# A change to a kernel

A Trainium2 kernel in Tile for eight cores. Each change is traced through the code before it is run; then its result is given, and at the end why.

## The inputs

From the reference program:

~~~python
D_MODEL = 2048
BATCH = 1
SEQ = 256
DEPTH = 1
BRANCH_W = D_MODEL // 2
N_BRANCHES = 3
CONV_A_WIDTH = 31
ATT_PATTERNS = ((128, 1), (512, 4), (2048, 16))
ATT_GROUPS = len(ATT_PATTERNS)
ATT_HEADS = 8
ATT_HEAD_DIM = BRANCH_W // ATT_HEADS
ATT_W = ATT_GROUPS * ATT_HEADS * ATT_HEAD_DIM
ATT_BLOCK = 128
CONV_C_WIDTH = 3
OFF_Q = 2 * BRANCH_W
OFF_K = OFF_Q + ATT_W
OFF_V = OFF_K + ATT_W
OFF_C = OFF_V + ATT_W
OFF_G = OFF_C + 3 * BRANCH_W
N_IN = OFF_G + N_BRANCHES * D_MODEL
MOE_EXPERTS = 64
MOE_TOPK = 8
MOE_GROUPS = 8
MOE_TOPK_GROUPS = 4
MOE_FFN = D_MODEL // 8
MOE_SHARED_FFN = MOE_FFN
MOE_ROUTED_SCALE = 2.5
MOE_BLOCK = 128
LN_EPS = 1e-5
NEG_INF = -1e30
kernel_name = "hybrid_gated_conformer_dilated_shortconv_moe"
_drawn_inputs = setup_float32
def setup_float32(seed: int = 0) -> dict:
    key = jax.random.key(0)
    ks = jax.random.split(key, 21)
    L, D, F = DEPTH, D_MODEL, MOE_FFN
    beta = (8.0 * DEPTH) ** -0.25
    def nrm(k, shape, scale):
        return jax.random.normal(k, shape, jnp.float32) * scale
    return {
        "x": nrm(ks[0], (BATCH, SEQ, D), 1.0),
        "w_in": nrm(ks[1], (L, D, N_IN), D ** -0.5),
        "conv_a_w": nrm(ks[2], (L, CONV_A_WIDTH, BRANCH_W), CONV_A_WIDTH ** -0.5),
        "conv_a_b": nrm(ks[3], (L, BRANCH_W), 0.01),
        "ln_a_g": 1.0 + nrm(ks[4], (L, BRANCH_W), 0.01),
        "ln_a_b": nrm(ks[5], (L, BRANCH_W), 0.01),
        "conv_c_w": nrm(ks[6], (L, CONV_C_WIDTH, BRANCH_W), CONV_C_WIDTH ** -0.5),
        "w_branch": nrm(ks[7], (L, N_BRANCHES, BRANCH_W, D), BRANCH_W ** -0.5),
        "w_out": nrm(ks[8], (L, D, D), D ** -0.5 * beta),
        "ln1_g": 1.0 + nrm(ks[9], (L, D), 0.01),
        "ln1_b": nrm(ks[10], (L, D), 0.01),
        "router_w": nrm(ks[11], (L, D, MOE_EXPERTS), D ** -0.5),
        "router_bias": nrm(ks[12], (L, MOE_EXPERTS), 0.01),
        "w_gate": nrm(ks[13], (L, MOE_EXPERTS, D, F), D ** -0.5),
        "w_up": nrm(ks[14], (L, MOE_EXPERTS, D, F), D ** -0.5),
        "w_down": nrm(ks[15], (L, MOE_EXPERTS, F, D), F ** -0.5 * beta),
        "ws_gate": nrm(ks[16], (L, D, MOE_SHARED_FFN), D ** -0.5),
        "ws_up": nrm(ks[17], (L, D, MOE_SHARED_FFN), D ** -0.5),
        "ws_down": nrm(ks[18], (L, MOE_SHARED_FFN, D), MOE_SHARED_FFN ** -0.5 * beta),
        "ln2_g": 1.0 + nrm(ks[19], (L, D), 0.01),
        "ln2_b": nrm(ks[20], (L, D), 0.01),
    }
def setup_float32(seed=0):
    import zlib
    import numpy as np
    out = dict(_drawn_inputs(seed))
    spreads = {}
    factors = {'conv_a_b': 3.419, 'ln_a_g': 4.488, 'ln_a_b': 10.77, 'ln2_g': 33.893, 'ln2_b': 33.377}
    for name, (base, spread) in spreads.items():
        noise = np.random.default_rng([zlib.crc32(name.encode()), seed]).standard_normal(out[name].shape)
        drawn = base * np.exp(spread * noise) if base else spread * noise
        out[name] = __import__('jax').numpy.asarray(drawn.astype(out[name].dtype))
    for name, factor in factors.items():
        out[name] = (out[name] * factor).astype(out[name].dtype)
    return out
def setup_inputs():
    return {k: jnp.asarray(v).astype(jnp.bfloat16) for k, v in setup_float32(0).items()}
~~~

## The kernel

This version passes the check below. Parts that the changes do not touch are left out, as marked.

~~~python
import math
import ml_dtypes
import numpy as np
import concourse.bass as bass
import concourse.tile as tile
from concourse import mybir
BF = mybir.dt.bfloat16
F32 = mybir.dt.float32
I32 = mybir.dt.int32
ACT = mybir.ActivationFunctionType
ALU = mybir.AluOpType
AX = mybir.AxisListType
SH = ("core_a", "core_b", "hbm")
ALPHA = 2.0 ** 0.25
EPS = 1e-5
OFF_G = 14336
DEPTH = 4
def input_shard_spec():
    return {
        "conv_a_w": (None, None, SH),
        "conv_a_b": (None, SH),
        "ln_a_g": (None, SH),
# ... lines 23 to 29 left out
    }
def _const_bf():
    c = np.zeros((128, 12, 128), np.float32)
    c[:, 0] = np.eye(128)
# ... lines 34 to 42 left out
    return c.reshape(128, 1536).astype(ml_dtypes.bfloat16)
def _const_f32():
    c = np.zeros((128, 4, 128), np.float32)
    c[:, 0] = np.eye(128)
    p = np.arange(128)
    c[:, 1] = (p[:, None] % 16 == p[None, :] % 16) / 2048.0
    c[:, 3, 0] = 512 + p
    c[:, 3, 1] = 640 + p
    c[:, 2] = 1.0
    return c.reshape(128, 512)
def _tab():
    e0 = [0, 1, 11, 12, 13, 2, 5, 18]
    e1 = [8, 3, 6, 9, 4, 7, 10, 19]
    t = np.zeros((8, 4), np.int32)
    t[:, 0] = e0
    t[:, 1] = e1
    t[7, 2] = 1
    return t
def kernel(tc, ins, outs):
# ... lines 62 to 65 left out
    cbf_d = nc.inline_tensor(_const_bf(), name="cbf")
# ... lines 67 to 69 left out
    with ExitStack() as es:
        pool = lambda name, bufs, **kw: es.enter_context(tc.tile_pool(name=name, bufs=bufs, **kw))
        cst = pool("cst", 1)
        ring = pool("ring", 20)
        wk = pool("wk", 1)
        psum = pool("ps", 4, space=bass.MemoryType.PSUM)
        def gu(shape, dt=F32):
            return psum.tile(shape, dt, name="gu", tag="gu", bufs=4)
        def keep_warm(n):
            p = psum.tile([128, 512], F32, name="ps", tag="ps")
            for _ in range(n):
                nc.tensor.matmul(p[:], ident, cbf[:, 8:12, :].rearrange("p a b -> p (a b)"), start=True, stop=True)
        def ps(shape, dt=F32, **kw):
            return psum.tile(shape, dt, name="ps", tag="ps", **kw)
        X0 = cst.tile([128, 8, 256], BF, name="X0")
        X1 = cst.tile([128, 8, 2, 256], BF, name="X1")
        G8 = cst.tile([128, 8, 4], F32, name="G8")
        AC = [cst.tile([128, 8, 256], BF, name=f"AC{n}") for n in range(3)]
        RS = cst.tile([128, 2, 8, 256], BF, name="RS")
        HF = cst.tile([128, 4096], BF, name="HF")
        HA = HF[:].rearrange("p (t m c) -> p m t c", m=8, t=2)
        W2 = cst.tile([128, 2, 8], F32, name="W2")
        Z = cst.tile([128, 16, 256], BF, name="Z")
        nc.gpsimd.memset(Z[:], 0.0)
        MX = Z[:].rearrange("p a b -> p (a b)")
        cbf = cst.tile([128, 12, 128], BF, name="cbf")
        cbf_v = cbf_d[:, :].rearrange("p (a b) -> p a b", a=12)
        nc.scalar.dma_start(out=cbf[:, 0:1, :], in_=cbf_v[:, 0:1, :])
        xn = wk.tile([128, 2, 2048], BF, name="xn", tag="xn")
# ... lines 99 to 103 left out
        cf = cst.tile([128, 4, 128], F32, name="cf")
        ident = cbf[:, 0, :]
# ... lines 106 to 110 left out
        SYNC = mybir.DependencyInfo(mybir.DependencyClass.Sync, mybir.DependencyReason.DATA)
        def wdma(dst, src):
            d = nc.sync.dma_start(out=dst, in_=src)
            if gate[0] is not None:
                tc.add_manual_dep(d.ins, gate[0].name, SYNC)
                gate[0] = None
            if len(wq) >= depth[0]:
                tc.add_manual_dep(d.ins, wq[-depth[0]].name, SYNC)
            wq.append(d.ins)
        def wload(src, shape):
            t = ring.tile([128, 2048], BF, name="w", tag="w")
            v = t[:]
            if len(shape) == 2:
                v = v.rearrange("p (a b) -> p a b", b=shape[1])
            h = shape[0] // 2
            for a in range(2):
                wdma(v[:, a * h:a * h + h], src[:, a * h:a * h + h])
            return v
        win_k = w_in.rearrange("(k p) c -> p k c", p=128)
        def win_piece(col):
            return [wload(win_k[:, 8 * h:8 * h + 8, bass.ds(col, 256)], (8, 256)) for h in range(2)]
        pieces = [win_piece(blk0 * 1024 + 256 * j) for j in range(4)]
# ... lines 133 to 138 left out
        kr = lambda nm, e: ins[nm][0, e].rearrange("(k p) f -> p k f", p=128)
        wg, wu, wd = [], [], []
        def load_gu(e):
            wg.append([wload(kr("w_gate", e)[:, 8 * h:8 * h + 8], (8, 256)) for h in range(2)])
            wu.append([wload(kr("w_up", e)[:, 8 * h:8 * h + 8], (8, 256)) for h in range(2)])
        def load_down(hh):
            wd.append([[wload(ins["w_down"][0, 4 * hh + 2 * g:4 * hh + 2 * g + 2, :, 512 * q:512 * q + 512].rearrange("e (f p) d -> p (e f) d", p=128), (4, 512))
                        for g in range(2)] for q in range(4)])
        wsg = [wload(ins["ws_gate"][0].rearrange("(k p) f -> p k f", p=128)[:, 8 * h:8 * h + 8], (8, 256)) for h in range(2)]
        wsu = [wload(ins["ws_up"][0].rearrange("(k p) f -> p k f", p=128)[:, 8 * h:8 * h + 8], (8, 256)) for h in range(2)]
        wsd = [wload(ins["ws_down"][0, 128 * j:128 * j + 128, :], (2048,)) for j in range(2)]
        ET = mybir.EngineType
        order = es.enter_context(tc.manual_schedule(engines={ET.PE, ET.Activation, ET.DVE, ET.Pool}))
        is7v = nc.vector.value_load(tab_d[bass.ds(pid, 1), 2:3], min_val=0, max_val=1)
        is7a = nc.scalar.value_load(tab_d[bass.ds(pid, 1), 2:3], min_val=0, max_val=1)
        warm = cst.tile([1, 2], F32, name="warm")
        nc.vector.memset(warm[:], 0.0)
        nc.scalar.activation(warm[:, 0:1], warm[:, 1:2], ACT.Tanh)
        xT = wk.tile([128, 16, 256], BF, name="xT", tag="xT")
# ... lines 158 to 164 left out
        rows = cst.tile([37, 128], BF, name="rows")
# ... lines 166 to 172 left out
        lnp = cst.tile([128, 4, 256], BF, name="lnp")
        for j, nm in enumerate(("ln1_g", "ln1_b", "ln2_g", "ln2_b")):
            nc.scalar.dma_start(out=lnp[:, j, :],
                                in_=ins[nm][0].rearrange("(q o c) -> q o c", q=8, o=1).broadcast_to([8, 16, 256]))
        xs = cst.tile([128, 2, 256], BF, name="xs")
        for t in range(2):
            nc.scalar.dma_start(out=xs[:, t, :], in_=x[bass.ds(pid * 32 + 16 * t, 16), :].rearrange("i (q c) -> q i c", q=8))
        rwb = cst.tile([128, 16, 64], BF, name="rwb")
        nc.scalar.dma_start(out=rwb[:], in_=ins["router_w"][0].rearrange("(k p) e -> p k e", p=128))
        rbias = cst.tile([32, 64], BF, name="rbias")
        nc.scalar.dma_start(out=rbias[:], in_=ins["router_bias"][:, :].broadcast_to([32, 64]))
        def proj_half(p, pc, t):
            for k in range(16):
                nc.tensor.matmul(p[:, t, :], pc[k // 8][:, k % 8, 128 * t:128 * t + 128], xT[:, k, :],
                                 start=(k == 0), stop=(k == 15))
        def proj_piece(pc):
            p = gu([128, 2, 256])
            for t in range(2):
                for k in range(16):
                    nc.tensor.matmul(p[:, t, :], pc[k // 8][:, k % 8, 128 * t:128 * t + 128], xT[:, k, :],
                                     start=(k == 0), stop=(k == 15))
            return p
        groups = [list(range(8))]
        shared = [X0, X1, G8, *AC, RS, HF, W2]
        with tc.collective(replica_groups=groups, shared_outs=[s[:] for s in shared], sems=30) as cc:
            sems = list(cc.sems)
            def bcast(dst, src, **kw):
                s = sems.pop()
                inc = cc.remote_dma_broadcast_einops(dst, src, remote_sem=s, **kw)
                cc.wait_inc(s, inc, acquire=[dst])
            def evac(j, p):
                for t in range(2):
                    T = 2 * j + t
                    d = (T % 2) * 8 + T // 2 - T
                    pos = T + (is7v if j < 4 else is7a) * d if d else T
                    (nc.vector.tensor_copy if j < 4 else nc.scalar.copy)(Z[:, bass.ds(pos, 1), :], p[:, t:t + 1, :])
            G = [wk.tile([128, 2, 256], F32, name=f"G{n}", tag="G", bufs=3) for n in range(3)]
            act = [wk.tile([128, 256], BF, name=f"act{n}") for n in range(3)]
            F = lambda shape, nm, **kw: wk.tile(shape, F32, name=nm, **kw)
            for j in range(4):
                evac(j, proj_piece(pieces[j]))
                if j == 0:
                    pp = ps([128, 64], BF)
                    nc.tensor.transpose(pp[:, 0:37], rows[:, :], ident[0:37, 0:37])
                    prm = cst.tile([128, 37], F32, name="prm")
# ... lines 218 to 221 left out
            for j in range(4, 8):
                evac(j, proj_piece(pieces[j]))
                if j == 4:
# ... lines 225 to 232 left out
                    NG = 5
# ... lines 234 to 266 left out
            Q = [X0[:, 5, :], X1[:, 1, 1, :], X1[:, 4, 1, :]]
            K = [X0[:, 6, :], X1[:, 2, 1, :], X1[:, 5, 1, :]]
            V = [X1[:, 0, 1, :], X1[:, 3, 1, :], X1[:, 6, 1, :]]
            scale = 128.0 ** -0.5
            S_ = [ps([128, 4, 128]), ps([128, 4, 128]), ps([128, 4, 128])]
# ... lines 272 to 278 left out
            vt = wk.tile([128, 3, 2, 128], BF, name="vt")
# ... lines 280 to 285 left out
            P = [wk.tile([128, 6, 128], BF, name=f"P{qt}", tag=f"P{qt}") for qt in range(2)]
            SV = [[(S_[0][:, 0:3, :], slice(0, 3))], [(S_[1][:], slice(0, 4)), (S_[2][:, 0:2, :], slice(4, 6))]]
# ... lines 288 to 325 left out
            bcast(AC[0][:], act[0][:], repeat="R p f -> S p R f")
            def branch(n):
                p = ps([128, 2, 256])
                for dtl in range(2):
                    for r in range(8):
                        nc.tensor.matmul(p[:, dtl, :], wb[n][:, r, 128 * dtl:128 * dtl + 128], AC[n][:, r, :], start=(r == 0), stop=(r == 7))
                return p
            mg = F([128, 2, 256], "mg", tag="mg")
            mt = F([128, 2, 256], "mt", tag="mt")
            PT = [wk.tile([128, 6, 128], BF, name=f"PT{qt}") for qt in range(2)]
# ... lines 336 to 357 left out
            mT = wk.tile([128, 2, 2, 128], BF, name="mT")
            for dtl in range(2):
                r_ = lambda a: a.rearrange("p (s t i) -> p t s i", t=2, i=16)
                nc.vector.tensor_tensor(mT[:, dtl].rearrange("p t (s i) -> p t s i", i=16), r_(mg[:, dtl]), r_(mt[:, dtl]), ALU.add)
            def rs_chunk(q, t):
                bcast(RS[32 * q:32 * q + 32, t], MX[:, 512 * (2 * q + t):512 * (2 * q + t + 1)], rearrange="R (S i) (m c) -> S (m i) R c", sizes=dict(i=16, c=256))
            for q in range(4):
# ... lines 365 to 385 left out
            def layer_norm(ts, base, base_scale, gi, outs_, warm=0):
                n = len(ts)
                pacc = ps([128, n, 256])
                for r in range(8):
                    nc.tensor.matmul(pacc[:], ident, RS[:, ts[0]:ts[0] + n, r, :], start=(r == 0), stop=(r == 7))
                if warm:
                    keep_warm(6)
                y = F([128, 2, 256], "y", tag="y")
                sq = F([128, 2, 256], "sq", tag="sq")
                s2 = F([128, 4], "s2", tag="s2")
                for t in range(n):
                    nc.vector.scalar_tensor_tensor(y[:, t], base[:, ts[t]], base_scale, pacc[:, t], ALU.mult, ALU.add, accum_out=s2[:, t:t + 1])
                    nc.scalar.activation(sq[:, t], y[:, t], ACT.Square, accum_out=s2[:, n + t:n + t + 1])
                pstat = ps([128, 4])
                nc.tensor.matmul(pstat[:, 0:2 * n], blkones, s2[:, 0:2 * n], start=True, stop=True)
                if warm:
                    keep_warm(8)
                m3 = F([128, 8], "m3", tag="m3")
                nc.vector.tensor_copy(m3[:, 0:2 * n], pstat[:, 0:2 * n])
                nc.vector.tensor_tensor(m3[:, 4:4 + n], m3[:, 0:n], m3[:, 0:n], ALU.mult)
                nc.vector.scalar_tensor_tensor(m3[:, 4:4 + n], m3[:, n:2 * n], EPS, m3[:, 4:4 + n], ALU.add, ALU.subtract)
                nc.gpsimd.tensor_tensor(m3[:, 6:6 + n], m3[:, 4:4 + n], nhalf[:, 0:n], ALU.pow)
                for t in range(n):
                    nc.vector.scalar_tensor_tensor(y[:, t], y[:, t], m3[:, t:t + 1], lnp[:, gi, :], ALU.subtract, ALU.mult)
                for o in outs_:
                    for t in range(n):
                        nc.vector.scalar_tensor_tensor(o[:, t], y[:, t], m3[:, 6 + t:7 + t], lnp[:, gi + 1, :], ALU.mult, ALU.add)
            hf = cst.tile([128, 2, 256], F32, name="hf")
            hb = cst.tile([128, 2, 256], BF, name="hb")
            layer_norm([0, 1], xs, ALPHA, 0, [hb, hf], warm=1)
            for t in range(2):
                bcast(HF[:, 2048 * t:2048 * t + 2048], hb[:, t, :], repeat="R (m i) c -> S (R i) (m c)", sizes=dict(i=16))
            apd = wk.tile([128, 2, 2, 240], BF, name="apd", tag="mt")
            nc.gpsimd.memset(apd[:], 0.0)
            hl = wk.tile([128, 2, 256], BF, name="hl")
            nc.vector.tensor_tensor(hl[:], hf[:], hb[:], ALU.subtract)
            hT2 = []
            for nm, src in (("h", hb), ("l", hl)):
                pht = ps([128, 4, 128], BF)
                for j in range(4):
                    nc.tensor.transpose(pht[:, j, :], src[:, j // 2, 128 * (j % 2):128 * (j % 2) + 128], ident)
                t_ = wk.tile([128, 2, 8, 2, 16], BF, name=f"hT{nm}")
# ... lines 428 to 434 left out
            R = lambda shape, nm: wk.tile(shape, F32, name=nm)
            SENT = -1e30
# ... lines 437 to 447 left out
            SENT = -1e30
# ... lines 449 to 466 left out
            sa = wk.tile([128, 2, 32], BF, name="sa")
# ... lines 468 to 481 left out
            nc.vector.reciprocal(ws[:], ws[:])
            gate[0] = nc.vector.tensor_scalar(wt[:], wt[:], ws[:, 0:1], 2.5, ALU.mult, ALU.mult).ins
            bcast(W2[:], wt[:], rearrange="R (t i) (S e) -> S (R i) t e", sizes=dict(t=2, e=8))
            load_gu(2)
            load_gu(3)
            load_down(0)
            for e in range(4, 8):
                load_gu(e)
            load_down(1)
            tri_ones = cbf[:, 8:10, :].rearrange("p a b -> p (a b)")
            zero_tri = cbf[:, 7:9, :].rearrange("p a b -> p (a b)")
            ones = cbf[:, 9, :]
            tri = cbf[:, 8, :]
            iota = cbf[:, 10:12, :].rearrange("p a b -> p (a b)")
            selb = wk.tile([128, 2, 8], BF, name="selb")
            nc.vector.tensor_scalar(selb[:], W2[:], 0.0, None, ALU.is_gt)
            ppos = ps([128, 3, 8])
            nc.tensor.matmul(ppos[:, 2, :], ones, selb[:, 0, :], start=True, stop=False)
            nc.tensor.matmul(ppos[:, 2, :], ones, selb[:, 1, :], start=False, stop=True)
            nc.tensor.matmul(ppos[:, 0, :], tri, selb[:, 0, :], start=True, stop=True)
            nc.tensor.matmul(ppos[:, 1, :], ones, selb[:, 0, :], start=True, stop=False)
            nc.tensor.matmul(ppos[:, 1, :], tri, selb[:, 1, :], start=False, stop=True)
            cnt = wk.tile([1, 8], I32, name="cnt")
            nc.vector.tensor_scalar(cnt[:], ppos[0:1, 2, :], 1.0, None, ALU.max)
            posm = wk.tile([128, 2, 8], F32, name="posm")
            nc.vector.tensor_scalar(posm[:], ppos[:, 0:2, :], -512.0, None, ALU.add)
            w2h = wk.tile([128, 2, 8], BF, name="w2h")
            w2l = wk.tile([128, 2, 8], BF, name="w2l")
            nc.vector.tensor_copy(w2h[:], W2[:])
            nc.vector.tensor_tensor(w2l[:], W2[:], w2h[:], ALU.subtract)
            engs = {"pe": nc.tensor, "act": nc.scalar, "dve": nc.vector}
            shp1, shp2 = {}, {}
            _, ns = nc.values_load_multi_w_load_instructions(
                cnt[0:1, 0:8], engines=[ET.PE, ET.Activation, ET.DVE], min_val=1, max_val=256,
                skip_runtime_bounds_check_because="a count of the 256 tokens, raised to at least 1")
            for nm, eng in engs.items():
                for e in range(8):
                    (shp1 if nm == "pe" else shp2)[nm, e] = eng.shape_register(e)
                for e in range(0, 8, 4):
                    if nm == "pe":
                        eng.move_shape([shp1[nm, e + i] for i in range(4)], [[(1, ns[e + i])] for i in range(4)])
                    else:
                        eng.move_shape([shp2[nm, e + i] for i in range(4)], [[(1, ns[e + i]), (256, 2)] for i in range(4)])
            AS = X1
            XT, SEL, SELT, AT = {}, {}, {}, {}
            def out_chunk(dst, p, i):
                (nc.vector.tensor_copy if i % 2 else nc.scalar.copy)(dst, p)
            shs = None
            WS, WSL, EG = {}, {}, {}
            def prep_sel(e):
                sel = SEL[e] = wk.tile([128, 2, 256], BF, name="sel", tag="sel", bufs=4)
                eng = nc.vector if e < 2 else nc.gpsimd
                for t in range(2):
                    eng.tensor_scalar(sel[:, t, :], iota, posm[:, t, e:e + 1], None, ALU.is_equal)
            def prep(e):
                sel = SEL[e]
                p = ps([128, 2, 256], BF)
                for sb in range(2):
                    for t in range(2):
                        nc.tensor.transpose(p[:, sb, 128 * t:128 * t + 128], sel[:, t, 128 * sb:128 * sb + 128], ident)
                st_ = SELT[e] = wk.tile([128, 2, 256], BF, name="selt", tag="selt", bufs=4)
                nc.scalar.copy(st_[:], p[:])
                pw = ps([128, 2])
                for sb in range(2):
                    for m, (t, w_) in enumerate(((0, w2h), (1, w2h), (0, w2l), (1, w2l))):
                        nc.tensor.matmul(pw[:, sb:sb + 1], sel[:, t, 128 * sb:128 * sb + 128], w_[:, t, e:e + 1], start=(m == 0), stop=(m == 3))
                wsl = WSL[e] = wk.tile([128, 2], F32, name="wsl", tag="wsl", bufs=4)
                nc.scalar.copy(wsl[:], pw[:])
            def stage_a(e):
                sel = SEL[e]
                xt = XT[e] = wk.tile([128, 16, 256], BF, name="xt", tag="xT" if e % 2 else "xn")
                sr = shp1["pe", e]
                for kk in range(8):
                    pg_ = ps([128, 2, 256])
                    for j in range(2):
                        k = 2 * kk + j
                        for t in range(2):
                            nc.tensor.matmul(pg_[:, j, :].shape_from_register(sr), HA[:, k // 2, t, 128 * (k % 2):128 * (k % 2) + 128],
                                             sel[:, t, :].shape_from_register(sr), start=(t == 0), stop=(t == 1))
                    if kk % 2:
                        q_ = shp2["dve", e]
                        nc.vector.tensor_copy(xt[:, 2 * kk:2 * kk + 2, :].shape_from_register(q_), pg_[:].shape_from_register(q_))
                    else:
                        q_ = shp2["act", e]
                        nc.scalar.activation(xt[:, 2 * kk:2 * kk + 2, :].shape_from_register(q_), pg_[:].shape_from_register(q_), ACT.Copy)
            def stage_b(e, o):
                g_ = gub[e % 2 + o]
                xt = XT[e]
                sr = shp1["pe", e]
                ww = wu[e] if o else wg[e]
                for ft in range(2):
                    for k in range(16):
                        nc.tensor.matmul(g_[:, ft, :].shape_from_register(sr), ww[k // 8][:, k % 8, 128 * ft:128 * ft + 128],
                                         xt[:, k, :].shape_from_register(sr), start=(k == 0), stop=(k == 15))
                if o == 0:
                    eg = EG[e] = wk.tile([128, 2, 256], F32, name="eg", tag="ca")
                    nc.scalar.activation(eg[:], g_[:], ACT.Tanh, scale=0.5)
                    nc.vector.scalar_tensor_tensor(eg[:], eg[:], 1.0, g_[:], ALU.add, ALU.mult)
                else:
                    ea = AT[e] = wk.tile([128, 2, 256], BF, name="ea", tag="ea", bufs=2)
                    nc.vector.scalar_tensor_tensor(ea[:], EG[e][:], 0.5, g_[:], ALU.mult, ALU.mult)
            def stage_c1(e):
                ea = AT[e]
                wsl = WSL[e]
                pt = ps([128, 2, 256], BF)
                for sb in range(2):
                    for f in range(2):
                        nc.tensor.transpose(pt[:, sb, 128 * f:128 * f + 128], ea[:, f, 128 * sb:128 * sb + 128], ident)
                asl = WS[e] = wk.tile([128, 2, 256], BF, name="asl", tag="asl", bufs=2)
                for sb in range(2):
                    nc.scalar.activation(asl[:, sb, :], pt[:, sb, :], ACT.Copy, scale=wsl[:, sb:sb + 1])
            def stage_c2(e):
                asl = WS[e]
                pas = ps([128, 2, 256])
                for f in range(2):
                    for sb in range(2):
                        nc.tensor.matmul(pas[:, f, :], asl[:, sb, 128 * f:128 * f + 128], SELT[e][:, sb, :], start=(sb == 0), stop=(sb == 1))
                nc.vector.tensor_copy(AS[:, e], pas[:])
            def shared_down():
                shp = ps([128, 2, 256])
                for t in range(2):
                    for q in range(8):
                        for f in range(2):
                            nc.tensor.matmul(shp[:, t, :], apd[:, f, t, 112 - 16 * q:240 - 16 * q], wsd[f][:, 256 * q:256 * q + 256],
                                             start=(q == 0 and f == 0), stop=(q == 7 and f == 1))
                nonlocal shs
                shs = wk.tile([128, 2, 256], F32, name="shs", tag="P0")
                nc.vector.scalar_tensor_tensor(shs[:], hf[:], ALPHA, shp[:], ALU.mult, ALU.add)
            def down_chunk(hh, q, t):
                p = ps([128, 512])
                for m in range(8):
                    nc.tensor.matmul(p[:], AS[:, 4 * hh + m // 2, m % 2, 128 * t:128 * t + 128], wd[hh][q][m // 4][:, m % 4, :], start=(m == 0), stop=(m == 7))
                d = MX[:, 512 * (2 * q + t):512 * (2 * q + t + 1)]
                if hh == 0:
                    out_chunk(d, p[:], t)
                else:
                    nc.vector.tensor_tensor(d, p[:], d, ALU.add)
                    bcast(RS[32 * q:32 * q + 32, t], d, rearrange="R (S i) (m c) -> S (m i) R c", sizes=dict(i=16, c=256))
            def finish(t):
                ob = wk.tile([128, 1, 256], BF, name="ob", tag="ob", bufs=2)
                layer_norm([t], shs, 1.0, 2, [ob])
                bcast(HF[:, 2048 * t:2048 * t + 2048], ob[:, 0, :], repeat="R (m i) c -> S (R i) (m c)", sizes=dict(i=16))
            for e in range(4):
                prep_sel(e)
            stage_a(0)
            prep(0)
            prep(1)
            for e in range(8):
                if e + 1 < 8 and e != 4:
                    stage_a(e + 1)
                stage_b(e, 0)
                if e >= 1 and e != 4:
                    stage_c1(e - 1)
                if e + 2 < 8:
                    prep(e + 2)
                stage_b(e, 2)
                if e >= 1 and e != 4:
                    stage_c2(e - 1)
                    if e + 3 < 8:
                        prep_sel(e + 3)
                if e == 4:
                    prep_sel(7)
                if e == 0:
                    shared_down()
                if e % 4 == 3:
                    stage_c1(e)
                    if e == 3:
                        stage_a(5)
                    stage_c2(e)
                    if e == 3:
                        for q in range(4):
                            for t in range(2):
                                down_chunk(0, q, t)
            for t in range(2):
                for q in range(4):
                    down_chunk(1, q, t)
                    if t == 1 and q == 2:
                        finish(0)
            keep_warm(12)
            finish(1)
        orow = out[0].rearrange("(r t i) d -> t r i d", t=2, i=16)
        for t in range(2):
            nc.sync.dma_start(out=orow[t], in_=HF[:, 2048 * t:2048 * t + 2048])
~~~

## The check

Each version is built for the chip and then run in the instruction-level simulator with its race detector on. The run must end, and the outputs must be finite and agree with the reference within bounds. A version can fail by a data race, a semaphore race, a deadlock, NaN or inf, wrong values, a read of memory that it has not written, or a refusal by the build. The simulator fills memory that was never written with NaN and refuses most reads of bytes that still belong to an earlier tile. Tile gives a tile its slot at its first write; tiles of one tag take their slots in the order in which the code first writes them, while other ready work may be reordered; a deadlock over slots is found when the kernel is built.

## Change 1, to the kernel above

~~~diff
--- before.py
+++ after.py
@@ -141,9 +141,11 @@
         def load_gu(e):
             wg.append([wload(kr("w_gate", e)[:, 8 * h:8 * h + 8], (8, 256)) for h in range(2)])
             wu.append([wload(kr("w_up", e)[:, 8 * h:8 * h + 8], (8, 256)) for h in range(2)])
-        def load_down(hh):
-            wd.append([[wload(ins["w_down"][0, 4 * hh + 2 * g:4 * hh + 2 * g + 2, :, 512 * q:512 * q + 512].rearrange("e (f p) d -> p (e f) d", p=128), (4, 512))
-                        for g in range(2)] for q in range(4)])
+        def load_down(q):
+            t = {}
+            for g in range(3, -1, -1):
+                t[g] = wload(ins["w_down"][0, 2 * g:2 * g + 2, :, 512 * q:512 * q + 512].rearrange("e (f p) d -> p (e f) d", p=128), (4, 512))
+            wd.append(t)
         wsg = [wload(ins["ws_gate"][0].rearrange("(k p) f -> p k f", p=128)[:, 8 * h:8 * h + 8], (8, 256)) for h in range(2)]
         wsu = [wload(ins["ws_up"][0].rearrange("(k p) f -> p k f", p=128)[:, 8 * h:8 * h + 8], (8, 256)) for h in range(2)]
         wsd = [wload(ins["ws_down"][0, 128 * j:128 * j + 128, :], (2048,)) for j in range(2)]
@@ -385,16 +387,18 @@
             nc.vector.memset(nhalf[:], -0.5)
             def layer_norm(ts, base, base_scale, gi, outs_, warm=0):
                 n = len(ts)
-                pacc = ps([128, n, 256])
-                for r in range(8):
-                    nc.tensor.matmul(pacc[:], ident, RS[:, ts[0]:ts[0] + n, r, :], start=(r == 0), stop=(r == 7))
+                pacc = []
+                for t in ts:
+                    pacc.append(ps([128, 256]))
+                    for r in range(8):
+                        nc.tensor.matmul(pacc[-1][:], ident, RS[:, t, r, :], start=(r == 0), stop=(r == 7))
                 if warm:
                     keep_warm(6)
                 y = F([128, 2, 256], "y", tag="y")
                 sq = F([128, 2, 256], "sq", tag="sq")
                 s2 = F([128, 4], "s2", tag="s2")
                 for t in range(n):
-                    nc.vector.scalar_tensor_tensor(y[:, t], base[:, ts[t]], base_scale, pacc[:, t], ALU.mult, ALU.add, accum_out=s2[:, t:t + 1])
+                    nc.vector.scalar_tensor_tensor(y[:, t], base[:, ts[t]], base_scale, pacc[t][:], ALU.mult, ALU.add, accum_out=s2[:, t:t + 1])
                     nc.scalar.activation(sq[:, t], y[:, t], ACT.Square, accum_out=s2[:, n + t:n + t + 1])
                 pstat = ps([128, 4])
                 nc.tensor.matmul(pstat[:, 0:2 * n], blkones, s2[:, 0:2 * n], start=True, stop=True)
@@ -417,6 +421,7 @@
                 bcast(HF[:, 2048 * t:2048 * t + 2048], hb[:, t, :], repeat="R (m i) c -> S (R i) (m c)", sizes=dict(i=16))
             apd = wk.tile([128, 2, 2, 240], BF, name="apd", tag="mt")
             nc.gpsimd.memset(apd[:], 0.0)
+            nc.gpsimd.memset(Z[:], 0.0)
             hl = wk.tile([128, 2, 256], BF, name="hl")
             nc.vector.tensor_tensor(hl[:], hf[:], hb[:], ALU.subtract)
             hT2 = []
@@ -482,17 +487,19 @@
             nc.vector.reciprocal(ws[:], ws[:])
             gate[0] = nc.vector.tensor_scalar(wt[:], wt[:], ws[:, 0:1], 2.5, ALU.mult, ALU.mult).ins
             bcast(W2[:], wt[:], rearrange="R (t i) (S e) -> S (R i) t e", sizes=dict(t=2, e=8))
-            load_gu(2)
-            load_gu(3)
-            load_down(0)
-            for e in range(4, 8):
+            for e in range(2, 8):
                 load_gu(e)
-            load_down(1)
-            tri_ones = cbf[:, 8:10, :].rearrange("p a b -> p (a b)")
-            zero_tri = cbf[:, 7:9, :].rearrange("p a b -> p (a b)")
+            for q in range(4):
+                load_down(q)
             ones = cbf[:, 9, :]
             tri = cbf[:, 8, :]
             iota = cbf[:, 10:12, :].rearrange("p a b -> p (a b)")
+            shp = ps([128, 2, 256])
+            for t in range(2):
+                for q in range(8):
+                    for f in range(2):
+                        nc.tensor.matmul(shp[:, t, :], apd[:, f, t, 112 - 16 * q:240 - 16 * q], wsd[f][:, 256 * q:256 * q + 256],
+                                         start=(q == 0 and f == 0), stop=(q == 7 and f == 1))
             selb = wk.tile([128, 2, 8], BF, name="selb")
             nc.vector.tensor_scalar(selb[:], W2[:], 0.0, None, ALU.is_gt)
             ppos = ps([128, 3, 8])
@@ -501,56 +508,64 @@
             nc.tensor.matmul(ppos[:, 0, :], tri, selb[:, 0, :], start=True, stop=True)
             nc.tensor.matmul(ppos[:, 1, :], ones, selb[:, 0, :], start=True, stop=False)
             nc.tensor.matmul(ppos[:, 1, :], tri, selb[:, 1, :], start=False, stop=True)
+            cntf = wk.tile([128, 8], F32, name="cntf")
             cnt = wk.tile([1, 8], I32, name="cnt")
             nc.vector.tensor_scalar(cnt[:], ppos[0:1, 2, :], 1.0, None, ALU.max)
             posm = wk.tile([128, 2, 8], F32, name="posm")
             nc.vector.tensor_scalar(posm[:], ppos[:, 0:2, :], -512.0, None, ALU.add)
-            w2h = wk.tile([128, 2, 8], BF, name="w2h")
-            w2l = wk.tile([128, 2, 8], BF, name="w2l")
-            nc.vector.tensor_copy(w2h[:], W2[:])
-            nc.vector.tensor_tensor(w2l[:], W2[:], w2h[:], ALU.subtract)
-            engs = {"pe": nc.tensor, "act": nc.scalar, "dve": nc.vector}
-            shp1, shp2 = {}, {}
-            _, ns = nc.values_load_multi_w_load_instructions(
-                cnt[0:1, 0:8], engines=[ET.PE, ET.Activation, ET.DVE], min_val=1, max_val=256,
-                skip_runtime_bounds_check_because="a count of the 256 tokens, raised to at least 1")
-            for nm, eng in engs.items():
-                for e in range(8):
-                    (shp1 if nm == "pe" else shp2)[nm, e] = eng.shape_register(e)
-                for e in range(0, 8, 4):
-                    if nm == "pe":
-                        eng.move_shape([shp1[nm, e + i] for i in range(4)], [[(1, ns[e + i])] for i in range(4)])
-                    else:
-                        eng.move_shape([shp2[nm, e + i] for i in range(4)], [[(1, ns[e + i]), (256, 2)] for i in range(4)])
-            AS = X1
-            XT, SEL, SELT, AT = {}, {}, {}, {}
-            def out_chunk(dst, p, i):
-                (nc.vector.tensor_copy if i % 2 else nc.scalar.copy)(dst, p)
-            shs = None
-            WS, WSL, EG = {}, {}, {}
+            nc.vector.tensor_scalar(cntf[:], ppos[:, 2, :], 1.0, None, ALU.max)
+            SEL = {}
             def prep_sel(e):
                 sel = SEL[e] = wk.tile([128, 2, 256], BF, name="sel", tag="sel", bufs=4)
                 eng = nc.vector if e < 2 else nc.gpsimd
                 for t in range(2):
                     eng.tensor_scalar(sel[:, t, :], iota, posm[:, t, e:e + 1], None, ALU.is_equal)
-            def prep(e):
-                sel = SEL[e]
-                p = ps([128, 2, 256], BF)
-                for sb in range(2):
-                    for t in range(2):
-                        nc.tensor.transpose(p[:, sb, 128 * t:128 * t + 128], sel[:, t, 128 * sb:128 * sb + 128], ident)
-                st_ = SELT[e] = wk.tile([128, 2, 256], BF, name="selt", tag="selt", bufs=4)
-                nc.scalar.copy(st_[:], p[:])
-                pw = ps([128, 2])
-                for sb in range(2):
-                    for m, (t, w_) in enumerate(((0, w2h), (1, w2h), (0, w2l), (1, w2l))):
-                        nc.tensor.matmul(pw[:, sb:sb + 1], sel[:, t, 128 * sb:128 * sb + 128], w_[:, t, e:e + 1], start=(m == 0), stop=(m == 3))
-                wsl = WSL[e] = wk.tile([128, 2], F32, name="wsl", tag="wsl", bufs=4)
-                nc.scalar.copy(wsl[:], pw[:])
+            for e in range(4):
+                prep_sel(e)
+            CAP = 512.0
+            offf = wk.tile([128, 9], F32, name="offf")
+            nc.vector.tensor_reduce(offf[:, 1:2], cntf[:], AX.X, ALU.max)
+            gp = nc.gpsimd
+            gp.memset(offf[:, 0:1], 0.0)
+            for e in range(1, 8):
+                gp.tensor_tensor(offf[:, e + 1:e + 2], offf[:, e:e + 1], cntf[:, e:e + 1], ALU.add)
+            nvf = wk.tile([128, 12], F32, name="nvf")
+            tot = offf[:, 8:9]
+            fits = wk.tile([128, 1], F32, name="fits")
+            gp.tensor_scalar(fits[:], tot, CAP, None, ALU.is_le)
+            gp.tensor_scalar(nvf[:, 0:8], offf[:, 0:8], fits[:, 0:1], None, ALU.mult)
+            gp.tensor_scalar(nvf[:, 8:9], tot, CAP, None, ALU.min)
+            for i, b in ((9, 256.0), (10, 384.0)):
+                gp.tensor_scalar(nvf[:, i:i + 1], tot, b, 511.0, ALU.is_gt, ALU.mult)
+            gp.tensor_scalar(nvf[:, 9:11], nvf[:, 9:11], 1.0, None, ALU.add)
+            gp.tensor_scalar(nvf[:, 11:12], tot, CAP, None, ALU.is_gt)
+            nvi = wk.tile([1, 12], I32, name="nvi")
+            gp.tensor_copy(nvi[:], nvf[0:1, :])
+            wfit = wk.tile([128, 2, 8], F32, name="wfit")
+            gp.tensor_scalar(wfit[:], W2[:], fits[:, 0:1], None, ALU.mult)
+            why = "a count of the 256 tokens, raised to at least 1"
+            load = lambda a, engines, lo, hi, w: nc.values_load_multi_w_load_instructions(
+                a, engines=engines, min_val=lo, max_val=hi, skip_runtime_bounds_check_because=w)[1]
+            ns = load(cnt[0:1, 0:8], [ET.PE, ET.Activation, ET.DVE], 1, 256, why)
+            pe_n = [nc.tensor.shape_register(e) for e in range(8)]
+            shp2 = {"act": [nc.scalar.shape_register(e) for e in range(8)], "dve": [nc.vector.shape_register(e) for e in range(8)]}
+            for e in range(0, 8, 4):
+                nc.tensor.move_shape(pe_n[e:e + 4], [[(1, ns[e + i])] for i in range(4)])
+                nc.scalar.move_shape(shp2["act"][e:e + 4], [[(1, ns[e + i]), (256, 2)] for i in range(4)])
+                nc.vector.move_shape(shp2["dve"][e:e + 4], [[(1, ns[e + i]), (256, 2)] for i in range(4)])
+            shs = wk.tile([128, 2, 256], F32, name="shs", tag="P0")
+            nc.vector.scalar_tensor_tensor(shs[:], hf[:], ALPHA, shp[:], ALU.mult, ALU.add)
+            EA = X1
+            XT, EG = {}, {}
+            SW = wk.tile([128, 2, 768], BF, name="SW")
+            offp = load(nvi[0:1, 0:8], [ET.Pool], 0, 512, "an offset, zero unless all slots fit in 512")
+            def pack_sel(e):
+                for t in range(2):
+                    gp.tensor_scalar(SW[:, t, bass.ds(offp[e], 256)], iota, posm[:, t, e:e + 1], wfit[:, t, e:e + 1], ALU.is_equal, ALU.mult)
             def stage_a(e):
                 sel = SEL[e]
                 xt = XT[e] = wk.tile([128, 16, 256], BF, name="xt", tag="xT" if e % 2 else "xn")
-                sr = shp1["pe", e]
+                sr = pe_n[e]
                 for kk in range(8):
                     pg_ = ps([128, 2, 256])
                     for j in range(2):
@@ -559,15 +574,15 @@
                             nc.tensor.matmul(pg_[:, j, :].shape_from_register(sr), HA[:, k // 2, t, 128 * (k % 2):128 * (k % 2) + 128],
                                              sel[:, t, :].shape_from_register(sr), start=(t == 0), stop=(t == 1))
                     if kk % 2:
-                        q_ = shp2["dve", e]
+                        q_ = shp2["dve"][e]
                         nc.vector.tensor_copy(xt[:, 2 * kk:2 * kk + 2, :].shape_from_register(q_), pg_[:].shape_from_register(q_))
                     else:
-                        q_ = shp2["act", e]
+                        q_ = shp2["act"][e]
                         nc.scalar.activation(xt[:, 2 * kk:2 * kk + 2, :].shape_from_register(q_), pg_[:].shape_from_register(q_), ACT.Copy)
             def stage_b(e, o):
                 g_ = gub[e % 2 + o]
                 xt = XT[e]
-                sr = shp1["pe", e]
+                sr = pe_n[e]
                 ww = wu[e] if o else wg[e]
                 for ft in range(2):
                     for k in range(16):
@@ -578,87 +593,122 @@
                     nc.scalar.activation(eg[:], g_[:], ACT.Tanh, scale=0.5)
                     nc.vector.scalar_tensor_tensor(eg[:], eg[:], 1.0, g_[:], ALU.add, ALU.mult)
                 else:
-                    ea = AT[e] = wk.tile([128, 2, 256], BF, name="ea", tag="ea", bufs=2)
-                    nc.vector.scalar_tensor_tensor(ea[:], EG[e][:], 0.5, g_[:], ALU.mult, ALU.mult)
-            def stage_c1(e):
-                ea = AT[e]
-                wsl = WSL[e]
-                pt = ps([128, 2, 256], BF)
-                for sb in range(2):
-                    for f in range(2):
-                        nc.tensor.transpose(pt[:, sb, 128 * f:128 * f + 128], ea[:, f, 128 * sb:128 * sb + 128], ident)
-                asl = WS[e] = wk.tile([128, 2, 256], BF, name="asl", tag="asl", bufs=2)
-                for sb in range(2):
-                    nc.scalar.activation(asl[:, sb, :], pt[:, sb, :], ACT.Copy, scale=wsl[:, sb:sb + 1])
-            def stage_c2(e):
-                asl = WS[e]
-                pas = ps([128, 2, 256])
-                for f in range(2):
-                    for sb in range(2):
-                        nc.tensor.matmul(pas[:, f, :], asl[:, sb, 128 * f:128 * f + 128], SELT[e][:, sb, :], start=(sb == 0), stop=(sb == 1))
-                nc.vector.tensor_copy(AS[:, e], pas[:])
-            def shared_down():
-                shp = ps([128, 2, 256])
-                for t in range(2):
-                    for q in range(8):
-                        for f in range(2):
-                            nc.tensor.matmul(shp[:, t, :], apd[:, f, t, 112 - 16 * q:240 - 16 * q], wsd[f][:, 256 * q:256 * q + 256],
-                                             start=(q == 0 and f == 0), stop=(q == 7 and f == 1))
-                nonlocal shs
-                shs = wk.tile([128, 2, 256], F32, name="shs", tag="P0")
-                nc.vector.scalar_tensor_tensor(shs[:], hf[:], ALPHA, shp[:], ALU.mult, ALU.add)
-            def down_chunk(hh, q, t):
-                p = ps([128, 512])
-                for m in range(8):
-                    nc.tensor.matmul(p[:], AS[:, 4 * hh + m // 2, m % 2, 128 * t:128 * t + 128], wd[hh][q][m // 4][:, m % 4, :], start=(m == 0), stop=(m == 7))
-                d = MX[:, 512 * (2 * q + t):512 * (2 * q + t + 1)]
-                if hh == 0:
-                    out_chunk(d, p[:], t)
-                else:
-                    nc.vector.tensor_tensor(d, p[:], d, ALU.add)
-                    bcast(RS[32 * q:32 * q + 32, t], d, rearrange="R (S i) (m c) -> S (m i) R c", sizes=dict(i=16, c=256))
-            def finish(t):
-                ob = wk.tile([128, 1, 256], BF, name="ob", tag="ob", bufs=2)
-                layer_norm([t], shs, 1.0, 2, [ob])
-                bcast(HF[:, 2048 * t:2048 * t + 2048], ob[:, 0, :], repeat="R (m i) c -> S (R i) (m c)", sizes=dict(i=16))
-            for e in range(4):
-                prep_sel(e)
+                    nc.vector.scalar_tensor_tensor(EA[:, e], EG[e][:], 0.5, g_[:], ALU.mult, ALU.mult)
             stage_a(0)
-            prep(0)
-            prep(1)
             for e in range(8):
-                if e + 1 < 8 and e != 4:
+                if e + 1 < 8:
                     stage_a(e + 1)
                 stage_b(e, 0)
-                if e >= 1 and e != 4:
-                    stage_c1(e - 1)
-                if e + 2 < 8:
-                    prep(e + 2)
                 stage_b(e, 2)
-                if e >= 1 and e != 4:
-                    stage_c2(e - 1)
-                    if e + 3 < 8:
-                        prep_sel(e + 3)
+                if e < 4:
+                    prep_sel(e + 4)
+                    pack_sel(2 * e)
+                    pack_sel(2 * e + 1)
                 if e == 4:
-                    prep_sel(7)
-                if e == 0:
-                    shared_down()
-                if e % 4 == 3:
-                    stage_c1(e)
-                    if e == 3:
-                        stage_a(5)
-                    stage_c2(e)
-                    if e == 3:
-                        for q in range(4):
+                    why2 = "an offset, size or flag clamped where it was computed"
+                    offs = load(nvi[0:1, 0:8], [ET.PE], 0, 512, why2)
+                    cap_ = load(nvi[0:1, 8:11], [ET.PE, ET.Activation, ET.DVE], 1, 512, why2)
+                    ovf = load(nvi[0:1, 11:12], [ET.PE, ET.DVE], 0, 1, why2)[0]
+                    pe_o = [None] + [nc.tensor.shape_register(8 + i) for i in range(7)]
+                    pe_i = [None] + [nc.tensor.shape_register(15 + i) for i in range(7)]
+                    for a in (1, 5):
+                        b = min(a + 4, 8)
+                        nc.tensor.move_shape(pe_o[a:b], [[(1, ns[i]), (offs[i], 2)] for i in range(a, b)])
+                        nc.tensor.move_shape(pe_i[a:b], [[(1, ns[i]), (0, 2)] for i in range(a, b)])
+                    blk = {}
+                    for nm, eng, base in (("pe", nc.tensor, 22), ("act", nc.scalar, 8), ("dve", nc.vector, 8)):
+                        blk[nm] = [eng.shape_register(base + i) for i in range(3)]
+                        eng.move_shape(blk[nm], [[(1, cap_[i])] for i in range(3)])
+            pw = ps([128, 4, 256], BF)
+            for b in range(4):
+                for t in range(2):
+                    nc.tensor.transpose(pw[:, b, 128 * t:128 * t + 128], SW[:, t, 128 * b:128 * b + 128], ident)
+            SWT = wk.tile([128, 4, 256], BF, name="SWT")
+            nc.scalar.copy(SWT[:], pw[:])
+            for arm in tc.Switch({ET.PE: ovf, ET.DVE: ovf}, 2):
+                if arm == 1:
+                    AS = wk.tile([128, 8, 2, 256], BF, name="AS", tag="xn")
+                    for e in range(8):
+                        so = wk.tile([128, 2, 256], BF, name="so", tag="sel", bufs=4)
+                        for t in range(2):
+                            nc.vector.tensor_scalar(so[:, t, :], iota, posm[:, t, e:e + 1], W2[:, t, e:e + 1], ALU.is_equal, ALU.mult)
+                        p = ps([128, 2, 2, 256], BF)
+                        for sb in range(2):
                             for t in range(2):
-                                down_chunk(0, q, t)
+                                nc.tensor.transpose(p[:, 0, sb, 128 * t:128 * t + 128], so[:, t, 128 * sb:128 * sb + 128], ident)
+                            for f in range(2):
+                                nc.tensor.transpose(p[:, 1, sb, 128 * f:128 * f + 128], EA[:, e, f, 128 * sb:128 * sb + 128], ident)
+                        tr = wk.tile([128, 2, 2, 256], BF, name="tr", tag="ca")
+                        nc.vector.tensor_copy(tr[:], p[:])
+                        pa = ps([128, 2, 256])
+                        for f in range(2):
+                            for sb in range(2):
+                                nc.tensor.matmul(pa[:, f, :], tr[:, 1, sb, 128 * f:128 * f + 128], tr[:, 0, sb, :], start=(sb == 0), stop=(sb == 1))
+                        nc.vector.tensor_copy(AS[:, e], pa[:])
+                    for q in range(4):
+                        for t in range(2):
+                            p = ps([128, 512])
+                            for m in range(16):
+                                nc.tensor.matmul(p[:], AS[:, m // 2, m % 2, 128 * t:128 * t + 128], wd[q][m // 4][:, m % 4, :], start=(m == 0), stop=(m == 15))
+                            nc.vector.tensor_copy(MX[:, 512 * (2 * q + t):512 * (2 * q + t + 1)], p[:])
+            YT, PY = {}, {}
+            def down_y(q):
+                PY[q] = [gu([128, 512]) for _ in range(4)]
+                for e in range(7, -1, -1):
+                    for j in range(4):
+                        for f in range(2):
+                            w_ = wd[q][e // 2][:, (e % 2) * 2 + f, 128 * j:128 * j + 128]
+                            p = PY[q][j]
+                            if e:
+                                nc.tensor.matmul(p[:].shape_from_register(pe_o[e]), w_,
+                                                 EA[:, e, f, :].unsqueeze(1).broadcast_to([128, 2, 256]).shape_from_register(pe_i[e]), start=(f == 0), stop=(f == 1))
+                            else:
+                                nc.tensor.matmul(p[:, 0:256].shape_from_register(pe_n[0]), w_, EA[:, e, f, :].shape_from_register(pe_n[0]), start=(f == 0), stop=(f == 1))
+                yt = YT[q] = wk.tile([128, 8, 512], BF, name="yt", tag="xT" if q % 2 else "xn")
+                for j in range(4):
+                    if j % 2:
+                        nc.vector.tensor_copy(yt[:, j, :].shape_from_register(blk["dve"][0]), PY[q][j][:].shape_from_register(blk["dve"][0]))
+                    else:
+                        nc.scalar.activation(yt[:, j, :].shape_from_register(blk["act"][0]), PY[q][j][:].shape_from_register(blk["act"][0]), ACT.Copy)
+            def down_t(q):
+                yt = YT[q]
+                for h in range(2):
+                    p = ps([128, 2, 512], BF)
+                    for j in range(4):
+                        for b in range(2):
+                            nc.tensor.transpose(p[:, b, 128 * j:128 * j + 128], yt[:, j, 128 * (2 * h + b):128 * (2 * h + b) + 128], ident)
+                    if h == 0:
+                        nc.scalar.copy(yt[:, 4:6, :], p[:])
+                    else:
+                        for b in range(2):
+                            r_ = blk["dve"][1 + b]
+                            nc.vector.tensor_copy(yt[:, 6 + b, :].shape_from_register(r_), p[:, b, :].shape_from_register(r_))
+            def down_s(q):
+                yt = YT[q]
+                for t in range(2):
+                    p = ps([128, 512])
+                    for b in (0, 2, 3, 1):
+                        l_ = SWT[:, b, 128 * t:128 * t + 128]
+                        if b < 2:
+                            nc.tensor.matmul(p[:], l_, yt[:, 4 + b, :], start=(b == 0), stop=(b == 1))
+                        else:
+                            r_ = blk["pe"][b - 1]
+                            nc.tensor.matmul(p[:].shape_from_register(r_), l_, yt[:, 4 + b, :].shape_from_register(r_), start=False, stop=False)
+                    d = MX[:, 512 * (2 * q + t):512 * (2 * q + t + 1)]
+                    nc.vector.tensor_tensor(d, p[:], d, ALU.add)
+                    rs_chunk(q, t)
+            for q in range(4):
+                down_y(q)
+                if q >= 1:
+                    down_s(q - 1)
+                down_t(q)
+            keep_warm(3)
+            down_s(3)
+            keep_warm(12)
+            ob = wk.tile([128, 2, 256], BF, name="ob")
+            layer_norm([0, 1], shs, 1.0, 2, [ob])
             for t in range(2):
-                for q in range(4):
-                    down_chunk(1, q, t)
-                    if t == 1 and q == 2:
-                        finish(0)
-            keep_warm(12)
-            finish(1)
+                bcast(HF[:, 2048 * t:2048 * t + 2048], ob[:, t, :], repeat="R (m i) c -> S (R i) (m c)", sizes=dict(i=16))
         orow = out[0].rearrange("(r t i) d -> t r i d", t=2, i=16)
         for t in range(2):
             nc.sync.dma_start(out=orow[t], in_=HF[:, 2048 * t:2048 * t + 2048])
~~~

### Trace

1. The hunks in order.
- `load_down(q)`: 4 ring tiles per q, g from 3 to 0, all experts of one 512-column block.
- `layer_norm`: one `[128,256]` PSUM tile per t replaces the joint tile.
- `Z` gets a second memset on Pool.
- Loads become experts 2..7, then 16 down tiles. `shp` matmuls move before `ppos`.
- `cntf`, `offf`, `nvf`, `fits`, `nvi`, `wfit` are new. `w2h`, `w2l`, `prep`, `SELT`, `WSL` go.
- `SW [128,2,768]` and `pack_sel` are new. Shape registers are re-indexed, and offset registers are added.
- `EA` takes X1. `stage_c1`, `stage_c2`, `down_chunk` and `finish` go.
- Added: transposes of `SW` into `SWT`, a `tc.Switch` overflow arm, `down_y`, `down_t`, `down_s`, and one final `layer_norm([0, 1], ...)`.

2. Ring. Experts 2..7 take 24 tiles and the down tiles take 16, in a ring of 20. The 16 down tiles can all be live together, which the overflow arm needs. Expert weights are read in loading order, and `stage_b(7, 2)` precedes every reader of `wd`. For its slot, each later load therefore waits only on earlier PE work, and no cycle appears.

3. `layer_norm`. The first call has ts=[0,1], so `pacc[t]` for t in range(2) exists. The last call has the same indices. Two accumulators, one keep_warm tile and `pstat` make four tiles of tag "ps". Each group owns a bank, so no `start` clears the other's bits. The item is sound.

4. `Z`. Does the second memset destroy data still being sent? MX aliases Z, and `rs_chunk` reads it through `bcast`, so Tile orders the memset after those reads. Where the overflow arm is not taken, `down_s` then adds into zero: `nc.vector.tensor_tensor(d, p[:], d, ALU.add)`, with one PSUM input and one SBUF input, which VectorE allows.

5. Semaphores. Removed: 8 broadcasts of RS in `down_chunk` and 2 of HF in `finish`. Added: 8 calls of `rs_chunk` and 2 HF broadcasts. The draw on `sems=30` is unchanged.

6. `sel` slots. `for e in range(4): prep_sel(e)` fills four. At e=0, `prep_sel(4)` needs the slot of sel 0, whose reader `stage_a(0)` is already issued. At e=3, `prep_sel(7)` needs sel 3, read by `stage_a(3)`, issued at e=2. `stage_a(7)`, at e=6, follows. Nothing waits on later work.

7. Overlapping outputs. `pe_o` is `[(1, ns[i]), (offs[i], 2)]`: a matmul writes n columns at 0 and again at the offset. Could the copies overlap, so that the f=1 matmul adds twice? That would need n_e > off_e. `tensor_reduce(offf[:, 1:2], cntf[:], AX.X, ALU.max)` makes off_1 the largest count, and later offsets only grow. With n0=30, n1=40 and a maximum of 45, off_1=45 and the copies are 0..39 and 45..84. Disjoint.

8. Does a later `start=True` damage finished columns? The Trainium skill's PSUM page says `first_mm` clears bits and not data, over the bank. Experts run from 7 down to 0, each completing both f before the next. Expert e's low copy ends at n_e, at or below off_{e+1}, so finished columns survive. The gap [n0, off_1) is covered by the low copy of the expert with the largest count. Every column below tot is written.

9. PSUM sizes. `ps([128, 4, 256], BF)`, `ps([128, 2, 512], BF)` and `ps([128, 2, 2, 256], BF)` are each 2048 bytes, one bank. `gu([128, 512])` is one bank, and four of them fill the "gu" slots after the last `stage_b`. The code defining `gub` is left out. Pool touches only `cntf`, `offf`, `W2`, `posm` and other SBUF tiles; `ppos` is read by VectorE only.

10. Who writes `SW`? The only writer is `SW[:, t, bass.ds(offp[e], 256)]` in `pack_sel`, for e=0..7, two per trip of e=0..3. There is no memset of `SW`. The reader is `SW[:, t, 128 * b:128 * b + 128]` for b=0..3, columns 0..511. Expert 0 writes 0..255, and the last written column is off_7+255. Columns up to 511 are covered only if off_7 >= 256.

11. Is off_7 >= 256 guaranteed? off_7 = max + n1 + ... + n6. There are 256 tokens with 8 choices each over 64 experts: 2048/64 = 32 on average. Six experts average 192, so with a maximum of 50 off_7 is about 242, and columns 498..511 are never written. A core below average, with n near 27 and a maximum of 40, gives 202 and leaves 458..511. A core that overflows has offsets 0 through `fits` and leaves 256..511. All eight cores would have to reach 256 for full coverage; no line enforces it.

12. Does a later limit hide those columns? The transpose takes all 128 columns of block 3, and `nc.scalar.copy(SWT[:], pw[:])` copies everything. `down_s` uses `SWT[:, 3, ...]` as the stationary operand over all 128 partitions. `blk["pe"][2]` is 1 or 512 columns, never 0, by `gp.tensor_scalar(nvf[:, 9:11], nvf[:, 9:11], 1.0, None, ALU.add)`. Even a small tot computes one column with the unwritten slots. A zero in yt would not remove a NaN weight.

13. `yt` has a related gap. `yt[:, j, :].shape_from_register(blk["dve"][0])` writes only min(tot,512) columns. `down_t` transposes `yt[:, j, 128 * (2 * h + b):128 * (2 * h + b) + 128]` for all four blocks, so columns tot..511. With tot=290, columns 290..511 of each j are not written by this tile; the slot "xn" or "xT" still holds bytes of earlier tiles. Zero weights were meant to cancel them, but the check refuses most reads of bytes that belong to an earlier tile. The printed lines do not show whether a register-limited write claims the whole row for the tile. The read comes after the `SW` read in PE order.

14. Remaining places. `yt[:, 6 + b, :]` is written and read under matching register lengths. `yt[:, 4:6, :]` is fully written before `down_s`. `yt` for q=2 reuses "xn" after `down_s(0)` has been issued. In the overflow arm `AS` uses the same slot after xt 6 and before yt 0. No further fault appears.

15. Weighing. The offset scheme holds in PSUM, and slots, ring and semaphores close. The first fault met is the PE transpose of `SW` columns past off_7+255, which no instruction writes; the data-dependent condition very likely holds on at least one core. The partial `yt` read, certain for tot<512, follows. If the unwritten bytes were merely taken as NaN, they would spread through `SWT` into MX. The forecast is a read of memory never written or still another tile's, with NaN as the alternative symptom.

Verdict before the run: it reads memory that it has not written, or goes out of bounds (chance of passing: 13 in 100).

### Result

The version produced NaN or inf.

~~~text
concourse.bass_interp.WorkerFailure: Worker process crashed during simulation: 2 (exit code 1), 4 (exit code 1), 5 (exit code 1), 6 (exit code 1), 7 (exit code 1), 8 (exit code 1)
Worker 2 raised bass_rust.NonfiniteError: ps_2548 has 27648 nan elements, 21.09375%
(The other workers' errors are in this exception's `raised`, and on stderr.)
~~~

## Trying a fix

Steps 10 to 12: `ps_2548` fits `pw`, since 27648 of 131072 elements is 108 unwritten `SW` columns times 256 tokens, so off_7 is 148. Step 13's partial `yt` read is the same slip, as is `PY` on overflow, where 512 columns are read but only the largest count written.

~~~diff
--- before.py
+++ after.py
@@ -535,5 +535,6 @@
             gp.tensor_scalar(fits[:], tot, CAP, None, ALU.is_le)
             gp.tensor_scalar(nvf[:, 0:8], offf[:, 0:8], fits[:, 0:1], None, ALU.mult)
-            gp.tensor_scalar(nvf[:, 8:9], tot, CAP, None, ALU.min)
+            gp.tensor_scalar(nvf[:, 8:9], tot, offf[:, 1:2], fits[:, 0:1], ALU.subtract, ALU.mult)
+            gp.tensor_tensor(nvf[:, 8:9], nvf[:, 8:9], offf[:, 1:2], ALU.add)
             for i, b in ((9, 256.0), (10, 384.0)):
                 gp.tensor_scalar(nvf[:, i:i + 1], tot, b, 511.0, ALU.is_gt, ALU.mult)
@@ -559,4 +560,5 @@
             XT, EG = {}, {}
             SW = wk.tile([128, 2, 768], BF, name="SW")
+            gp.memset(SW[:], 0.0)
             offp = load(nvi[0:1, 0:8], [ET.Pool], 0, 512, "an offset, zero unless all slots fit in 512")
             def pack_sel(e):
@@ -666,4 +668,5 @@
                                 nc.tensor.matmul(p[:, 0:256].shape_from_register(pe_n[0]), w_, EA[:, e, f, :].shape_from_register(pe_n[0]), start=(f == 0), stop=(f == 1))
                 yt = YT[q] = wk.tile([128, 8, 512], BF, name="yt", tag="xT" if q % 2 else "xn")
+                gp.memset(yt[:, 0:4, :], 0.0)
                 for j in range(4):
                     if j % 2:
~~~

The memsets give every transposed column a finite value, and on overflow the first size becomes the largest count, which some expert's low copy covers. No tile or semaphore is added. Pool's `yt` memset waits only on `down_s(q - 2)`, already issued. The remaining risk is a fault past the transposes, in the overlapping PSUM writes or the final broadcasts, which no run has yet reached; it weighs moderately. Chance of passing: 72 in 100.

The patched version passed the check.

The run confirms that the fault is gone, though on no chip. Clearing `SW` cures it. The hunks for `yt` and `nvf` ran only together with it and are not proven needed. Each `yt` copy now also waits for a Pool memset. "Waits only on `down_s(q - 2)`" is false for q below 2: there the slot comes from `xt` 6, or the arm's `AS`, and `xt` 7.

## Why change 1 failed

The check fills never-written memory with NaN, and here the fixed-width read of `SW` needed all its columns written. Before the change, `prep` transposed one expert's `sel`, whose 256 columns `prep_sel` writes whole at a fixed place. The single packed `SW` lost that: its windows end where the routing counts put them.

On a chip the fault would do harm wherever the leftover bytes of `SW` are not zero. `SWT` copies them whole, `down_s` uses all 128 partitions of block 3 as weights, and at least one output column is always computed from stale `yt` slots. No printed line clears those bytes; a chip run is not run.

The trace in hindsight. The trace's cause was right, but its forecast named a read of unwritten memory as the failure; the result was NaN, which step 15 gave only as the alternative symptom. Steps 10 to 12 decided it. Step 11's "off_7 is about 242" was an estimate for an average core, far above the offset that the message implies.

Step 3 is false: "Two accumulators, one keep_warm tile and `pstat` make four" misses the second `keep_warm(8)`. The first call takes five "ps" tiles and the last call three. The fifth can reuse the slot of `pacc[0]`, already read by then.

On step 13: the first run stopped earlier, and the patched version clears `yt[:, 0:4, :]`. Steps 7 and 8 hold only where the slots fit. On a core that overflows, `fits` makes every offset 0, so the two copies coincide and columns from the largest count up are not written, while `cap_[0]` was 512. Step 14's "No further fault appears" passed over that read. The patched version lowers the size to the largest count there.

To carry over. When slots are packed at data-dependent offsets into a tile that is then read at a fixed width, compute the last written column for the smallest offsets and look for a memset or another write that covers the rest, or a read cut to the written part. Zero weights meant to cancel unused slots must themselves be written.
